# A change to a kernel

A Trainium2 kernel in raw Bass. Each change is traced through the code before it is run; then its result is given, and at the end why.

## The inputs

From the reference program:

~~~python
D_MODEL = 1024
BATCH = 1
SEQ = 1024
DEPTH = 2
DEC_BATCH = 8
DEC_SEQ = 4
PAST_LEN = 2048
PAGE_SIZE = 128
RET_HEADS = 4
RET_QK_DIM = D_MODEL // RET_HEADS
RET_V_DIM = 2 * RET_QK_DIM
RET_CHUNK = 128
SWA_HEAD_DIM = 64
SWA_Q_HEADS = D_MODEL // SWA_HEAD_DIM
SWA_KV_HEADS = 4
SWA_GROUP = SWA_Q_HEADS // SWA_KV_HEADS
WINDOW = 128
SWA_BLOCK = WINDOW
D_FF = 4 * D_MODEL
ROPE_THETA = 10000.0
EPS = 1e-6
NEG_INF = -1e30
N_RET = (DEPTH + 1) // 2
N_SWA = DEPTH // 2
kernel_name = "hybrid_retention_swa_sink_decoder_step"
_drawn_inputs = setup_inputs
def setup_inputs(seed: int = 0) -> dict:
    key = jax.random.key(seed)
    ks = jax.random.split(key, 16)
    f32 = jnp.float32
    nrm = lambda k, shape, scale: jax.random.normal(k, shape, f32) * scale
    L = min(WINDOW, PAST_LEN)
    ret_in = 2 * RET_HEADS * RET_QK_DIM + 2 * RET_HEADS * RET_V_DIM
    swa_in = (SWA_Q_HEADS + 2 * SWA_KV_HEADS) * SWA_HEAD_DIM
    return {
        "x_prompt": nrm(ks[0], (BATCH, SEQ, D_MODEL), 1.0),
        "x_sample": nrm(ks[1], (DEC_BATCH, DEC_SEQ, D_MODEL), 1.0),
        "state_ret": nrm(ks[2], (N_RET, DEC_BATCH, RET_HEADS, RET_QK_DIM, RET_V_DIM), 0.5),
        "cache_swa_k": nrm(ks[3], (N_SWA, DEC_BATCH, L, SWA_KV_HEADS, SWA_HEAD_DIM), 1.0),
        "cache_swa_v": nrm(ks[4], (N_SWA, DEC_BATCH, L, SWA_KV_HEADS, SWA_HEAD_DIM), 1.0),
        "norm_mix": 1.0 + nrm(ks[5], (DEPTH, D_MODEL), 0.1),
        "norm_ffn": 1.0 + nrm(ks[6], (DEPTH, D_MODEL), 0.1),
        "ret_w_in": nrm(ks[7], (N_RET, D_MODEL, ret_in), D_MODEL ** -0.5),
        "ret_w_out": nrm(ks[8], (N_RET, RET_HEADS * RET_V_DIM, D_MODEL), (RET_HEADS * RET_V_DIM) ** -0.5),
        "swa_w_qkv": nrm(ks[9], (N_SWA, D_MODEL, swa_in), D_MODEL ** -0.5),
        "swa_q_norm": 1.0 + nrm(ks[10], (N_SWA, SWA_HEAD_DIM), 0.1),
        "swa_k_norm": 1.0 + nrm(ks[11], (N_SWA, SWA_HEAD_DIM), 0.1),
        "swa_sinks": nrm(ks[12], (N_SWA, SWA_Q_HEADS), 1.0),
        "swa_w_o": nrm(ks[13], (N_SWA, SWA_Q_HEADS * SWA_HEAD_DIM, D_MODEL), (SWA_Q_HEADS * SWA_HEAD_DIM) ** -0.5),
        "ffn_w_up": nrm(ks[14], (DEPTH, D_MODEL, D_FF), D_MODEL ** -0.5),
        "ffn_w_down": nrm(ks[15], (DEPTH, D_FF, D_MODEL), D_FF ** -0.5),
    }
def setup_inputs(seed=0):
    import zlib
    import numpy as np
    out = dict(_drawn_inputs(seed))
    spreads = {}
    factors = {'swa_q_norm': 6.26, 'swa_sinks': 8.0}
    for name, (base, spread) in spreads.items():
        noise = np.random.default_rng([zlib.crc32(name.encode()), seed]).standard_normal(out[name].shape)
        drawn = base * np.exp(spread * noise) if base else spread * noise
        out[name] = __import__('jax').numpy.asarray(drawn.astype(out[name].dtype))
    for name, factor in factors.items():
        out[name] = (out[name] * factor).astype(out[name].dtype)
    return out
~~~

## The kernel

This version passes the check below. Parts that the changes do not touch are left out, as marked.

~~~python
import numpy as np
import concourse.bass as bass
from concourse import mybir
from contextlib import ExitStack
F32 = mybir.dt.float32
F32R = mybir.dt.float32r
ALU = mybir.AluOpType
ACT = mybir.ActivationFunctionType
AX = mybir.AxisListType
P = 128
D = 1024
SEQ = 1024
NB, NT = 8, 4
NS = NB * NT
TOK = SEQ + NS
TB, NTB = 352, 3
DT = D // P
RH, DK, DV = 4, 256, 512
CH = SEQ // P
PAST = 2048
WIN = 128
HD = 64
KVH = 4
NPAIR, GR = 2, 4
# ... lines 25 to 27 left out
NEG = -1e30
THETA = 10000.0
KG = 4
RING = 4
# ... lines 32 to 38 left out
N_SLABS = FFN1_SLAB + FFC * FFN_SLABS
RET_MT, FFN_MT, SWA_MT = 12 + DT, 4 + DT, 6 + DT
# ... lines 41 to 46 left out
C_ID, C_ONE, C_GAIN = 0, P, 2 * P
C_EPS = C_GAIN + 4 * DT
C_BM = C_EPS + 1
C_QN, C_KN, C_QX, C_KX = (C_BM + NB + i for i in range(4))
C_SINK = C_KX + 1
# ... lines 52 to 58 stand in the diff
    with ExitStack() as ctx:
        base = (nc.sbuf_base + 31) // 32 * 32
        def at(name, offset, shape, dt):
            return nc.alloc_sbuf_tensor_at(name, shape, dt, offset=base + offset)
        TT = TOK * 4
        o_x, o_hhi, o_hlo = 0, DT * TT, 2 * DT * TT
        o_ahi = 3 * DT * TT
# ... lines 66 to 71 left out
        o_work = (o_cst + 4 * C_N + 31) // 32 * 32
        x = at("x", o_x, [P, DT, TOK], F32)
        hhi = at("hhi", o_hhi, [P, DT, TOK], F32R)
        hlo = at("hlo", o_hlo, [P, DT, TOK], F32R)
# ... lines 76 to 80 left out
        rst = at("rst", o_rst, [P, TOK], F32)
        cst = at("cst", o_cst, [P, C_N], F32)
        ident = cst[:, C_ID:C_ID + P]
        ones = cst[:, C_ONE:C_ONE + P]
        eps = cst[:, C_EPS:C_EPS + 1]
# ... lines 86 to 92 left out
        o_r = o_v + (CH + 1) * DV * 4
        s_ret = at("s_ret", o_r, [P, 2, DV], F32)
        sc_t = at("sc_t", o_r + 4096, [P, 2, P], F32)
        k_tok = at("k_tok", o_r + 5120, [P, 2, DK], F32)
# ... lines 97 to 102 stand in the diff
        k4 = at("k4", o_r + 11072, [P, 2, 4, NS], F32)
        v4 = at("v4", o_ahi, [P, 4, 4, NS], F32)
        o_t = at("o_t", o_ahi, [P, 4, TOK], F32)
        tmp = at("tmp", o_alo, [P, 4, TOK], F32)
        s0 = at("s0", o_alo, [P, 4, 2, DV], F32)
        sq = at("sq", o_work, [P, 2, TOK], F32)
        ssum = at("ssum", o_work + 2 * TT, [P, TOK], F32)
        relu = at("relu", o_work + 4 * TT, [P, 2, TOK], F32)
        a2 = at("a2", o_work + 6 * TT, [P, 2, TOK], F32)
        q_a = at("q_a", o_work, [P, GR, TOK], F32)
        k_z = at("k_z", o_work + 4 * TT, [P, 2, TOK], F32)
        o_a = o_work + 6 * TT
        v_a = at("v_a", o_a, [P, CH + 1, P], F32)
        acst = at("acst", o_a + 4608, [P, A_N], F32)
        ast = at("ast", o_a + 4608 + 4 * A_N, [P, 96], F32)
        o_b = o_a + 4992 + 4 * A_N
        kc = at("kc", o_b, [P, NB, P], F32)
        vc = at("vc", o_b + 4096, [P, NB, P], F32)
        nk = at("nk", o_b + 8192, [P, 2, P], F32)
        vt_a = at("vt_a", o_b + 9216, [P, TOK], F32)
# ... lines 123 to 136 stand in the diff
        w_in = [sem(f"w_in{i}") for i in range(RING)]
        w_hi = sem("w_hi")
        w_lo = sem("w_lo")
        slab_used = sem("slab_used")
        mt_free = sem("mt_free")
# ... lines 142 to 144 left out
        h_hi = sem("h_hi")
# ... lines 146 to 154 stand in the diff
        dve_seq = sem("dve_seq")
# ... lines 156 to 180 left out
        ac_in = sem("ac_in")
# ... lines 182 to 191 stand in the diff
        nk_kept = sem("nk_kept")
# ... lines 193 to 195 left out
        kct_kept = sem("kct_kept")
# ... lines 197 to 220 left out
        def bank_set(m):
            return ps[:, 3 * (m % 2):3 * (m % 2) + NTB, 0:TB]
        def blocks(tile):
            return tile.rearrange("p (b t) -> p b t", b=NTB)
        HU = 2 * CH
        def turned(p, k):
# ... lines 227 to 232 stand in the diff
                for i in range(a, b):
# ... lines 234 to 281 left out
            sp.dma_start(acst[:, :], attn_consts).then_inc(ac_in, 16)
            for p in range(NPAIR):
# ... lines 284 to 287 left out
                feats = slice(2 * p * HD, (2 * p + 2) * HD)
                if p:
                    sp.wait_ge(os_done, p)
# ... lines 291 to 297 stand in the diff
                    sp.dma_start(vs_out[:, 0:WIN - NT, :], cache_v[:, NT:WIN, :]).then_inc(swa_out, 16)
                slabs(quad, 15, 19)
                sp.wait_ge(av_kept, 3 * (p + 1))
                sp.dma_start(vp_out[:, feats], v_a[:, CH - 1, :]).then_inc(swa_out, 16)
# ... lines 302 to 304 left out
                sp.wait_ge(nk_kept, 4 * (p + 1))
                sp.dma_start(kp_out[:, feats], nk[:, 0, :]).then_inc(swa_out, 16)
# ... lines 307 to 316 left out
            sp.wait_ge(swa_out, 16 * (2 + NPAIR * (2 + 2 * NB)))
# ... lines 318 to 321 left out
        def _(pool):
            def sum_squares(phase):
                for k in range(DT):
                    n = phase * DT + k
# ... lines 326 to 332 stand in the diff
                        pool.tensor_tensor(ssum[:, :], ssum[:, :], sq[:, k % 2, :], ALU.add).then_inc(sum_done, 1)
# ... lines 334 to 336 left out
            for p in range(NPAIR):
# ... lines 338 to 353 left out
        def _(act):
            def split(quad, a, b, last=N_SLABS):
                for i in range(a + LEAD, b + LEAD):
                    if isinstance(quad, int) and 4 * quad + i >= last:
                        continue
                    act.wait_ge(w_in[i % RING], 16 * (quad + i // RING + 1))
                    if not (isinstance(quad, int) and 4 * quad + i < RING):
                        act.wait_ge(slab_used, quad * 4 + (i - RING + 1))
                    act.copy(whi[:, i % RING, :], wraw[:, i % RING, :]).then_inc(w_hi, 1)
            def gain_x(k, phase):
                g = C_GAIN + phase * DT + k
                act.mul(hhi[:, k, :], x[:, k, :], cst[:, g:g + 1]).then_inc(h_hi, 1)
                n = phase * DT + k
# ... lines 367 to 378 stand in the diff
                act.wait_ge(x_in[k], 16)
                gain_x(k, 0)
            def keep_v(h, e):
                for half in range(2):
                    act.wait_ge(v_turned, h * 9 + (2 * e + half + 1))
                    act.copy(v_tok[:, 4 * half:4 * half + 4, e * P:(e + 1) * P],
                             ps[:, 6 + half, :].rearrange("p (c f) -> p c f", c=4)).then_inc(v_kept, 1)
# ... lines 386 to 390 left out
            def norm_o(h, c):
# ... lines 392 to 406 left out
                act.mul(o_tok[0:rows, :], ps[0:rows, bank, :], stat[0:rows, 3:4]).then_inc(o_kept, 1)
            def ret_head(h, first, last):
                quad = h * (RET_SLABS // 4)
# ... lines 410 to 416 stand in the diff
                    if e:
# ... lines 418 to 420 left out
                act.copy(v_smp[:, :], ps[:, 4, :]).then_inc(v_kept, 1)
# ... lines 422 to 439 left out
            def ffn(c, slab0, mt0, a0, up0, phase, next_phase):
                quad = c * (FFN_SLABS // 4) + slab0 // 4
                for m in range(4):
# ... lines 443 to 449 stand in the diff
                    act.wait_ge(a2_done, up + 1)
                    act.copy(ahi[:, m, :], a2[:, m % 2, :]).then_inc(a_hi, 1)
                for m in range(DT):
                    split(quad, 8 + m, 9 + m)
                    if next_phase is not None:
                        act.wait_ge(mt_free, c * FFN_MT + (mt0 + 4 + m + 1))
                        gain_x(m, next_phase)
            def mlp(slab0, mt0, a0, up0, phase, next_phase):
                ffn(0, slab0, mt0, a0, up0, phase, None)
                with act.Fori(1, FFC - 1) as c:
# ... lines 460 to 472 stand in the diff
                    for a, b in ((0, HD // 2), (HD // 2, 0)):
                        act.dma_start(zr[half + a:half + a + HD // 2, m % 2, :],
                                      z_a[half + b:half + b + HD // 2, m % 2, :]).then_inc(zr_in[m % 2], 16)
                act.activation(zz[:, :], z_a[:, m % 2, :], ACT.Square).then_inc(zz_done, 1)
            def exponentials(u, k):
                slot, lo = u % 4, P if k < 2 else 0
                st = 32 + 16 * slot
                act.wait_ge(m_ready, u + 1)
                for j in range(GR):
                    act.activation(p_a[:, slot, j, lo:], p_a[:, slot, j, lo:], ACT.Exp,
                                   bias=ast[:, st + j:st + j + 1], accum_out=ast[:, st + 4 + j:st + 5 + j]
                                   ).then_inc(p_done, 1)
                act.activation(ast[:, st + 8:st + 12], ast[:, st + 8:st + 12], ACT.Exp).then_inc(p_done, 1)
            def keep_out(u, k):
# ... lines 487 to 489 left out
                act.copy(q_a[rows, :, c * P:(c + 1) * P],
                         ps[rows, 6 + k % 2, :].rearrange("p (r t) -> p r t", r=GR)).then_inc(out_kept, 1)
            def pair(p):
# ... lines 493 to 512 stand in the diff
                    act.wait_ge(swa_out, 16 * (2 + p * (2 + 2 * NB)))
# ... lines 514 to 533 stand in the diff
                        keep_out(u - 2, k - 2)
                    if k + 1 < HU:
                        exponentials(u + 1, k + 1)
# ... lines 537 to 539 left out
                    act.copy(pt_a[:, u % 2, 1, :], ps[:, 5, :]).then_inc(pt1_kept, 1)
# ... lines 541 to 561 left out
        def _(dve):
            def split(quad, a, b, last=N_SLABS):
                for i in range(a + LEAD, b + LEAD):
                    if isinstance(quad, int) and 4 * quad + i >= last:
                        continue
                    dve.wait_ge(w_hi, quad * 4 + (i + 1))
                    dve.tensor_tensor(wlo[:, i % RING, :], wraw[:, i % RING, :], f32(whi[:, i % RING, :]),
                                      ALU.subtract).then_inc(w_lo, 1)
            def gain_x(k, phase):
                g = C_GAIN + phase * DT + k
# ... lines 572 to 581 stand in the diff
            def add_x(k, m, slab_end):
                dve.wait_ge(slab_used, slab_end)
                dve.tensor_tensor(blocks(x[:, k, :]), bank_set(m), blocks(x[:, k, :]), ALU.add).then_inc(mt_free, 1)
            split(0, -LEAD, 0)
            for k in range(DT):
                gain_x(k, 0)
            N_SEQ = 12 + (CH + 1) + 1 + 3 + 2
# ... lines 589 to 762 left out
            total = [RH * N_SEQ]
            def chain(ins):
                total[0] += 1
# ... lines 766 to 791 stand in the diff
                st = 32 + 16 * slot
                dve.wait_ge(s_done, u + 1)
                if k >= 4:
                    dve.wait_ge(pt_done, turned(p, k - 3))
                scores = ps[:, 2 * (k % 2):2 * (k % 2) + 2, :].rearrange("p b (j n) -> p (b j) n", j=2)
                mask = acst[:, A_MASK + lo:A_MASK + 2 * P].unsqueeze(1).to_broadcast([P, GR, 2 * P - lo])
                dve.scalar_tensor_tensor(out=p_a[:, slot, :, lo:], in0=scores[:, :, lo:], scalar=HD ** -0.5,
                                         in1=mask, op0=ALU.mult, op1=ALU.add).then_inc(s_kept, 1)
                dve.wait_ge(s_kept, u + 1)
                sink = cst[:, C_SINK + PH * p + GR * (k % 2):C_SINK + PH * p + GR * (k % 2) + GR]
                chain(dve.tensor_reduce(ast[:, st + 12:st + 16], p_a[:, slot, :, lo:], AX.X, ALU.max))
                chain(dve.tensor_tensor(ast[:, st + 4:st + 8], ast[:, st + 12:st + 16], sink, ALU.max))
                chain(dve.tensor_scalar(ast[:, st:st + 4], ast[:, st + 4:st + 8], -1.0, None, ALU.mult))
                dve.tensor_tensor(ast[:, st + 8:st + 12], ast[:, st:st + 4], sink, ALU.add).then_inc(m_ready, 1)
            def denominators(p, k):
                u = p * HU + k
                st = 32 + 16 * (u % 4)
                dve.wait_ge(p_done, 5 * (u + 1))
                chain(dve.tensor_tensor(ast[:, st + 4:st + 8], ast[:, st + 4:st + 8], ast[:, st + 8:st + 12], ALU.add))
# ... lines 811 to 817 stand in the diff
                                    q_a[part, :, SEQ:TOK].rearrange("p r (b t) -> p r b t", b=NB)
                                    ).then_inc(qbd_ready, 1)
                dve.wait_ge(sm_in, 16 * (p + 1))
# ... lines 821 to 827 stand in the diff
                dve.wait_ge(sas_kept, 3 * (p + 1))
                sink = cst[0:NS, C_SINKS + p:C_SINKS + p + 1]
                chain(dve.tensor_reduce(ast[0:NS, 0:8], sa[0:NS, :, :], AX.X, ALU.max))
                chain(dve.tensor_scalar(ast[0:NS, 8:16], ast[0:NS, 0:8], sink, -1.0, ALU.max, ALU.mult))
# ... lines 832 to 839 left out
            def sample_out(p):
                dve.wait_ge(os_done, p + 1)
                for s in range(2):
                    part = slice(HD * s, HD * (s + 1))
                    view = ps[part, 7, 0:NB * NS].rearrange("p (b n) -> p b n", b=NB)[:, :, 16 * s:16 * s + 16]
                    dve.tensor_copy(q_a[part, :, SEQ:TOK].rearrange("p r (b t) -> p r b t", b=NB),
                                    view.rearrange("p b (r t) -> p r b t", r=GR)).then_inc(os_kept, 1)
# ... lines 847 to 872 stand in the diff
                        dve.tensor_copy(pt_a[:, u % 2, 0, :], ps[:, 4, :]).then_inc(pt0_kept, 1)
                    if k == 1:
                        sample_out(p)
                for r in range(GR):
                    dve.wait_ge(a_hi, SWA_A + 4 * p + r + 1)
                    dve.tensor_tensor(alo[:, r, :], q_a[:, r, :], f32(ahi[:, r, :]), ALU.subtract).then_inc(a_lo, 1)
# ... lines 879 to 890 left out
        def _(pe):
# ... lines 892 to 899 left out
            def product(m, mt, quad, i0, n_slabs, hi, lo, k_ready=None, between=None):
                for s in range(n_slabs):
                    i = i0 + s
                    pe.wait_ge(w_lo, quad * 4 + (i + 1))
                    if s == 0 and not (isinstance(mt, int) and mt < 2):
                        pe.wait_ge(mt_free, mt - 1)
                    for k in range(KG):
                        if k_ready is not None:
                            pe.wait_ge(k_ready[0], k_ready[1] + (s * KG + k + 1))
                        mm = passes(m, i % RING, s, k, hi, lo, s == 0 and k == 0, s == n_slabs - 1 and k == KG - 1)
                    mm.then_inc(slab_used, 1)
                    if between is not None:
                        between(s)
            def products(m, mt, quad, i0, a0):
                for j in range(2):
                    pe.wait_ge(w_lo, quad * 4 + (i0 + j + 1))
                    pe.wait_ge(mt_free, mt + (j - 1))
# ... lines 917 to 921 left out
                for j in range(2):
# ... lines 923 to 936 stand in the diff
                    if e:
                        pe.wait_ge(v_kept, h * 9 + (2 * e + half - 1))
                    for c in range(4):
                        t = (4 * half + c) * P
                        mm = pe.transpose(ps[:, 6 + half, c * P:(c + 1) * P], tmp[:, e, t:t + P], ident)
                    mm.then_inc(v_turned, 1)
            def scores(h, c):
                i = h * (CH + 1) + c
                rows = NS if c == CH else P
                tok = slice(c * P, c * P + rows)
# ... lines 947 to 994 left out
            def sample_heads(h):
# ... lines 996 to 999 left out
                for b in range(NB):
# ... lines 1001 to 1004 left out
                    bank = 6 * (b % 2)
# ... lines 1006 to 1009 left out
                    for j in range(2):
                        mm = pe.matmul(ps[:, bank + j, :], k_sel[:, b, j * P:(j + 1) * P], v_smp[:, :],
                                       start=True, stop=True)
                    mm.then_inc(sts_done, 1)
# ... lines 1014 to 1016 left out
            def ret_head(h, first):
# ... lines 1018 to 1026 stand in the diff
                turn_v(h, 3)
                pe.wait_ge(four_ready, 2 * (h + 1))
                for e in range(4):
                    mm = pe.transpose(ps[:, 4, e * P:(e + 1) * P], v4[:, e, :, :].rearrange("p r t -> p (r t)"), ident)
                mm.then_inc(v_turned, 1)
# ... lines 1032 to 1046 left out
            def ffn(c, slab0, mt0, a0, phase):
                quad = c * (FFN_SLABS // 4) + slab0 // 4
# ... lines 1049 to 1075 stand in the diff
                for half in range(2):
                    for b in range(4):
                        mm = pe.transpose(ps[:, 6 + half, b * P:(b + 1) * P], kc[:, 4 * half + b, :], ident)
                    mm.then_inc(kct_done, 1)
            def sample_scores(p):
                pe.wait_ge(qbd_ready, 2 * (p + 1))
# ... lines 1082 to 1090 stand in the diff
                pe.wait_ge(sa_ready, p + 1)
                for b in range(NB):
                    pe.transpose(ps[:, 7, b * NS:(b + 1) * NS], sa[0:NS, b, 0:P], ident[0:NS, 0:NS])
                for b in range(NB, 2 * NB):
                    mm = pe.transpose(ps[0:NS, 7, b * NS:(b + 1) * NS], sa[0:NS, b - NB, P:KEYS],
                                      ident[0:NS, 0:NS])
                mm.then_inc(pts_done, 1)
            def sample_out(p):
                pe.wait_ge(pts_kept, 2 * (p + 1))
                for b in range(NB):
                    out = ps[:, 7, b * NS:(b + 1) * NS]
                    pe.matmul(out, vc[:, b, :], pts[:, 0, b, :], start=True, stop=False)
                    mm = pe.matmul(out, v_a[0:NS, CH, :], pts[0:NS, 1, b, :], start=False, stop=True)
                mm.then_inc(os_done, 1)
            def block_scores(p, k):
                u, c, s = p * HU + k, k // 2, k % 2
                if k >= 2:
                    pe.wait_ge(s_kept, u - 1)
                lo = P if c == 0 else 0
                keys = slice((c - 1) * P + lo, (c + 1) * P)
                for r in range(GR):
                    col = (r % 2) * 2 * P
                    mm = pe.matmul(ps[:, 2 * s + r // 2, col + lo:col + 2 * P], q_a[:, r, c * P:(c + 1) * P],
                                   k_z[:, s, keys], start=True, stop=True)
                mm.then_inc(s_done, 1)
# ... lines 1116 to 1126 left out
            def block_out(p, k):
# ... lines 1128 to 1134 left out
                for t in range(0 if c else 1, 2):
                    mm = pe.matmul(ps[:, 6 + s, :], v_a[:, c - 1 + t, :], pt_a[:, u % 2, t, :],
                                   start=(t == 0 or c == 0), stop=(t == 1))
                mm.then_inc(pv_done, 1)
            def pair(p):
                n = SWA_SLAB + p * SWA_SLABS
                mt = SWA_MT0 + p * SWA_MT
# ... lines 1142 to 1176 stand in the diff
                    elif k == 1:
# ... lines 1178 to 1191 left out
    half = [np.arange(0, D // 2), np.arange(D // 2, D)]
# ... lines 1193 to 1215 left out
    half = width // 2
    inv = np.float32(THETA) ** (-np.arange(half, dtype=np.float32) / np.float32(half))
# ... lines 1218 to 1220 left out
def _constants():
# ... lines 1222 to 1229 left out
    scale = DK ** -0.5
# ... lines 1231 to 1237 left out
    cols[:, C_BM:C_BM + NB] = np.tile(seq, 4)[:, None] == np.arange(NB)
    masks = np.zeros((RH, P, P + NS), np.float32)
    for h in range(RH):
        masks[h, :, :P] = np.where(i[None, :] >= i[:, None], np.exp(-(i + 1.0) * lg[h])[:, None] * scale, 0.0)
# ... lines 1242 to 1248 stand in the diff
    s_mask = np.full((NS, NB, KEYS), NEG, np.float32)
    d = tq[:, None] + WIN - np.arange(WIN)[None, :]
    s_mask[:, :, :WIN] = np.where((d >= 0) & (d < WIN), 0.0, NEG)[:, None, :]
    for b in range(NB):
        for j in range(NT):
            s_mask[tq >= j, b, WIN + NT * b + j] = 0.0
# ... lines 1255 to 1263 left out
    cols, masks, decays, attn, s_mask, tables, attn_tables = _constants()
    gains = [inputs["norm_mix"][0], inputs["norm_ffn"][0], inputs["norm_mix"][1], inputs["norm_ffn"][1]]
    for phase, g in enumerate(gains):
# ... lines 1267 to 1302 left out
~~~

## The check

Each version is built for the chip and then run in the instruction-level simulator with its race detector on. The run must end, and the outputs must be finite and agree with the reference within bounds. A version can fail by a data race, a semaphore race, a deadlock, NaN or inf, wrong values, a read of memory that it has not written, or a refusal by the build. The simulator fills memory that was never written with NaN and refuses most reads of bytes that still belong to an earlier tile.

## Change 1, to the kernel above

~~~diff
--- before.py
+++ after.py
@@ -52,7 +52,7 @@
 C_SINKS = C_SINK + NPAIR * PH
 C_N = C_SINKS + NPAIR
 H_QDEC, H_KDEC, H_CDEC, H_QDS, H_KDS, H_CDS = range(6)
-A_BO, A_MASK, A_N = 0, P, P + 2 * P
+A_SEL, A_MASK, A_N = 0, 2, 2 + 2 * P
 KEYS = WIN + NS
 def trunk(nc, xT, weights, tables, attn_tables, consts, ret_masks, ret_decays, attn_consts, sample_mask,
           state_in, cache_k, cache_v, yT, state_p, kp_out, vp_out, state_s, ks_out, vs_out):
@@ -97,6 +97,8 @@
         o_tok = at("o_tok", o_r + 7168, [P, DV], F32)
         hmask = at("hmask", o_r + 9216, [P, P + NS], F32)
         stat = at("stat", o_r + 9856, [P, 4], F32)
+        inv = at("inv", o_r + 12096, [P, 2, 18], F32)
+        wide = at("wide", o_work + 6 * TT, [P, 18, HD], F32)
         hc = at("hc", o_r + 9888, [P, 6], F32)
         k_smp = at("k_smp", o_r + 9920, [P, DK], F32R)
         sc_smp = at("sc_smp", o_r + 10944, [P, NS], F32R)
@@ -123,14 +125,13 @@
         z_a = at("z_a", o_ahi, [P, 2, TOK], F32)
         zz = at("zz", o_ahi + 2 * TT, [P, TOK], F32)
         zr = at("zr", o_ahi + 3 * TT, [P, 2, TOK], F32)
-        nr = at("nr", o_ahi + 5 * TT, [P, TOK], F32)
         atab = at("atab", o_ahi + 6 * TT, [P, 2, TOK], F32)
         p_a = at("p_a", o_ahi, [P, 4, GR, 2 * P], F32)
         pt_a = at("pt_a", o_ahi + 16384, [P, 2, 2, GR * P], F32)
         sa = at("sa", o_ahi + 24576, [P, NB, KEYS], F32)
         q_bd = at("q_bd", o_ahi + 29696, [P, NB, NS], F32)
         pts = at("pts", o_ahi + 30720, [P, 2, NB, NS], F32)
-        bones = acst[:, A_BO:A_BO + P]
+        head_sel = acst[:, A_SEL:A_SEL + 2]
         ps = ctx.enter_context(nc.psum_tensor("ps", [P, 8, 512], F32))
         def sem(name):
             return ctx.enter_context(nc.semaphore(name))
@@ -146,9 +147,13 @@
         h_lo = sem("h_lo")
         sq_done = sem("sq_done")
         sum_done = sem("sum_done")
-        ssq_done = sem("ssq_done")
-        rst_sq = sem("rst_sq")
+        msum_done = sem("msum_done")
+        root_done = sem("root_done")
+        inv_done = sem("inv_done")
+        wide_done = sem("wide_done")
+        spread_done = sem("spread_done")
         rst_done = sem("rst_done")
+        zq_done = sem("zq_done")
         a2_done = sem("a2_done")
         a_hi = sem("a_hi")
         a_lo = sem("a_lo")
@@ -182,10 +187,7 @@
         zz_done = sem("zz_done")
         zr_in = [sem(f"zr_in{i}") for i in range(2)]
         zs_done = sem("zs_done")
-        hsum_done = sem("hsum_done")
-        hroot_done = sem("hroot_done")
         kz_zero = sem("kz_zero")
-        qk_ready = sem("qk_ready")
         av_turned = sem("av_turned")
         av_kept = sem("av_kept")
         nk_done = sem("nk_done")
@@ -227,6 +229,16 @@
             return p * (2 * HU - 2) + (k if k < 2 else 2 * k - 2)
         def f32(ap):
             return ap.bitcast(F32)
+        PARTS = ((6, slice(0, SEQ // 2)), (7, slice(SEQ // 2, SEQ)), (6, slice(SEQ, TOK)))
+        def norm_use(phase):
+            return phase if phase < 3 else phase + 5 * NPAIR
+        def tile_use(p, m):
+            return 3 + 5 * p + m
+        def wide_part(part):
+            bank, tok = PARTS[part]
+            return ps[:, bank, P - NS:P] if part == 2 else ps[:, bank, :]
+        def kept_before(p):
+            return 18 * p
         @block.sync
         def _(sp):
             def slabs(quad, a, b):
@@ -291,7 +303,7 @@
                 sp.dma_start(kc[:, :, :], cache_k[:, :, feats].rearrange("b k f -> k b f")).then_inc(kc_in, 16)
                 sp.dma_start(vc[:, :, :], cache_v[:, :, feats].rearrange("b k f -> k b f")).then_inc(kc_in, 16)
                 slabs(quad, 4, 15)
-                sp.wait_ge(qk_ready, 6 * (p + 1))
+                sp.wait_ge(zq_done, kept_before(p + 1))
                 sp.dma_start(sa[0:NS, :, :], sample_mask).then_inc(sm_in, 16)
                 if p == 0:
                     sp.dma_start(ks_out[:, 0:WIN - NT, :], cache_k[:, NT:WIN, :]).then_inc(swa_out, 16)
@@ -326,7 +338,7 @@
                     pool.wait_ge(sq_done, n + 1)
                     if k == 0:
                         if phase:
-                            pool.wait_ge(ssq_done, phase)
+                            pool.wait_ge(msum_done, norm_use(phase - 1) + 1)
                         pool.tensor_copy(ssum[:, :], sq[:, 0, :]).then_inc(sum_done, 1)
                     else:
                         pool.wait_ge(sum_done, n)
@@ -367,12 +379,10 @@
                 if n >= 2:
                     act.wait_ge(sum_done, n - 1)
                 act.activation(sq[:, k % 2, :], x[:, k, :], ACT.Square).then_inc(sq_done, 1)
-            def norm(phase):
-                act.wait_ge(ssq_done, phase + 1)
-                if phase:
-                    act.wait_ge(rst_done, phase)
-                act.activation(blocks(rst[:, :]), ps[:, 3:6, 0:TB], ACT.Sqrt, bias=eps, scale=1.0 / D
-                               ).then_inc(rst_sq, 1)
+            def roots(i, width):
+                act.wait_ge(msum_done, i + 1)
+                act.activation(inv[:, 0, :], ps[:, 7, 0:18], ACT.Sqrt, bias=eps, scale=1.0 / width
+                               ).then_inc(root_done, 1)
             split(0, -LEAD, 0)
             act.wait_ge(c_in, 16)
             for k in range(DT):
@@ -410,7 +420,7 @@
                 mt = h * RET_MT
                 split(quad, 0, 2)
                 if first:
-                    norm(0)
+                    roots(norm_use(0), D)
                 split(quad, 2, 8)
                 for e in range(4):
                     split(quad, 8 + 2 * e, 10 + 2 * e)
@@ -443,7 +453,7 @@
                     up = c * 4 + (up0 + m)
                     split(quad, 2 * m, 2 * m + 2)
                     if m == 0 and phase is not None:
-                        norm(phase)
+                        roots(norm_use(phase), D)
                     act.wait_ge(mt_free, c * FFN_MT + (mt0 + m + 1))
                     act.wait_ge(a_lo, c * 4 + (a0 + m - 1))
                     act.activation(a2[:, m % 2, :], relu[:, m % 2, :], ACT.Square).then_inc(a2_done, 1)
@@ -460,13 +470,6 @@
                     ffn(c, slab0, mt0, a0, up0, None, None)
                 ffn(FFC - 1, slab0, mt0, a0, up0, None, next_phase)
             mlp(FFN0_SLAB, FFN0_MT, FFN0_A, 0, 1, 2)
-            def head_roots(p, m, t):
-                i = 5 * p + m
-                act.wait_ge(hsum_done, 3 * i + t + 1)
-                if t == 0 and i:
-                    act.wait_ge(qk_ready, 6 * p + m if m else 6 * p)
-                act.activation(nr[:, t * TB:(t + 1) * TB], ps[:, 6 + t % 2, 0:TB], ACT.Sqrt, bias=eps,
-                               scale=1.0 / HD).then_inc(hroot_done, 1)
             def square_head(p, m):
                 act.wait_ge(mt_free, SWA_MT0 + p * SWA_MT + m + 1)
                 for half in range(0, P, HD):
@@ -493,20 +496,20 @@
                 quad = (SWA_SLAB + p * SWA_SLABS) // 4
                 for m in range(6):
                     split(quad, 2 * m, 2 * m + 1)
+                    if m > 1:
+                        roots(tile_use(p, m - 1), HD)
+                    elif m == 1 and p:
+                        roots(tile_use(p, 0), HD)
+                    split(quad, 2 * m + 1, 2 * m + 2)
                     if m == 0:
-                        split(quad, 1, 2)
-                        if p == 0:
-                            norm(2)
-                    else:
-                        head_roots(p, m - 1, 0)
-                        head_roots(p, m - 1, 1)
-                        split(quad, 2 * m + 1, 2 * m + 2)
-                        head_roots(p, m - 1, 2)
-                    if m == 1:
                         for half in range(2):
                             act.wait_ge(kct_done, 2 * p + half + 1)
                             act.copy(kc[:, 4 * half:4 * half + 4, :],
                                      ps[:, 6 + half, :].rearrange("p (b f) -> p b f", b=4)).then_inc(kct_kept, 1)
+                        if p == 0:
+                            roots(norm_use(2), D)
+                    elif m == 1 and p == 0:
+                        roots(tile_use(0, 0), HD)
                     if m < 5:
                         square_head(p, m)
                 if p:
@@ -514,20 +517,20 @@
                 for half in range(2):
                     act.wait_ge(av_turned, 3 * p + half + 1)
                     act.copy(v_a[:, 4 * half:4 * half + 4, :],
-                             ps[:, 6 + half, :].rearrange("p (c f) -> p c f", c=4)).then_inc(av_kept, 1)
+                             ps[:, half, :].rearrange("p (c f) -> p c f", c=4)).then_inc(av_kept, 1)
                 act.wait_ge(av_turned, 3 * p + 3)
-                act.copy(v_a[0:NS, CH, :], ps[0:NS, 4, 0:P]).then_inc(av_kept, 1)
+                act.copy(v_a[0:NS, CH, :], ps[0:NS, 2, 0:P]).then_inc(av_kept, 1)
                 act.wait_ge(nk_done, p + 1)
                 for s in range(2):
                     col, f = s * P + s * HD, slice(s * HD, (s + 1) * HD)
-                    act.copy(nk[:, 0, f], ps[:, 5, col:col + HD]).then_inc(nk_kept, 1)
-                    act.copy(nk[0:NS, 1, f], ps[0:NS, 5, 2 * P + col:2 * P + col + HD]).then_inc(nk_kept, 1)
+                    act.copy(nk[:, 0, f], ps[:, 3, col:col + HD]).then_inc(nk_kept, 1)
+                    act.copy(nk[0:NS, 1, f], ps[0:NS, 3, 2 * P + col:2 * P + col + HD]).then_inc(nk_kept, 1)
+                exponentials(p * HU, 0)
                 act.wait_ge(sa_max, p + 1)
                 for b in range(NB):
                     act.activation(sa[0:NS, b, :], sa[0:NS, b, :], ACT.Exp, bias=ast[0:NS, 8 + b:9 + b],
                                    accum_out=ast[0:NS, 16 + b:17 + b]).then_inc(sa_exp, 1)
                 act.activation(ast[0:NS, 24:32], ast[0:NS, 24:32], ACT.Exp).then_inc(sa_exp, 1)
-                exponentials(p * HU, 0)
                 for k in range(HU):
                     u = p * HU + k
                     if k >= 2:
@@ -572,10 +575,21 @@
                 dve.wait_ge(h_hi, phase * DT + k + 1)
                 dve.scalar_tensor_tensor(out=hlo[:, k, :], in0=x[:, k, :], scalar=cst[:, g:g + 1],
                                          in1=f32(hhi[:, k, :]), op0=ALU.mult, op1=ALU.subtract).then_inc(h_lo, 1)
+            def inverses(i):
+                dve.wait_ge(root_done, i + 1)
+                dve.reciprocal(inv[:, 1, :], inv[:, 0, :]).then_inc(inv_done, 1)
+                if i:
+                    dve.wait_ge(spread_done, 3 * i)
+                dve.wait_ge(inv_done, i + 1)
+                dve.tensor_copy(wide[:, :, :], inv[:, 1, :].unsqueeze(2).to_broadcast([P, 18, HD])
+                                ).then_inc(wide_done, 1)
             def norm(phase):
-                dve.wait_ge(rst_sq, phase + 1)
-                dve.reciprocal(rst[:, :], rst[:, :]).then_inc(rst_done, 1)
-                dve.wait_ge(rst_done, phase + 1)
+                i = norm_use(phase)
+                inverses(i)
+                for part, (bank, tok) in enumerate(PARTS):
+                    dve.wait_ge(spread_done, 3 * i + part + 1)
+                    dve.tensor_copy(rst[:, tok], wide_part(part)).then_inc(rst_done, 1)
+                dve.wait_ge(rst_done, 3 * (phase + 1))
             def read_normed(m, slab_end, out):
                 dve.wait_ge(slab_used, slab_end)
                 dve.tensor_tensor(blocks(out), bank_set(m), blocks(rst[:, :]), ALU.mult).then_inc(mt_free, 1)
@@ -766,26 +780,27 @@
                 ins.then_inc(dve_seq, 1)
                 dve.wait_ge(dve_seq, total[0])
             def rope_head(p, m):
-                i = 5 * p + m
                 z = z_a[:, m % 2, :]
                 gain, gain_x = (C_QN, C_QX) if m < GR else (C_KN, C_KX)
-                dve.wait_ge(hroot_done, 3 * i + 3)
-                dve.reciprocal(nr[:, :], nr[:, :]).then_inc(dve_seq, 1)
-                total[0] += 1
-                dve.wait_ge(zz_done, i + 1)
-                dve.wait_ge(zs_done, i + 1)
+                dve.wait_ge(zz_done, 5 * p + m + 1)
+                dve.wait_ge(zs_done, 5 * p + m + 1)
                 if m == 0:
                     dve.wait_ge(tab_in, 48 * RH + 16 * (p + 1))
                 chain(dve.scalar_tensor_tensor(out=z, in0=z, scalar=cst[:, gain:gain + 1], in1=atab[:, 0, :],
                                                op0=ALU.mult, op1=ALU.mult))
                 chain(dve.scalar_tensor_tensor(out=z, in0=zr[:, m % 2, :], scalar=cst[:, gain_x:gain_x + 1], in1=z,
                                                op0=ALU.mult, op1=ALU.add))
+            def finish_head(p, m, part):
+                tok = PARTS[part][1]
+                dve.wait_ge(spread_done, 3 * tile_use(p, m) + part + 1)
                 if m < GR:
-                    dve.tensor_tensor(q_a[:, m, :], z, nr[:, :], ALU.mult).then_inc(qk_ready, 1)
+                    dve.tensor_tensor(q_a[:, m, tok], z_a[:, m % 2, tok], wide_part(part), ALU.mult
+                                      ).then_inc(zq_done, 1)
                 else:
                     for s in range(2):
-                        part = slice(HD * s, HD * (s + 1))
-                        dve.tensor_tensor(k_z[part, s, :], z[part, :], nr[part, :], ALU.mult).then_inc(qk_ready, 1)
+                        half = slice(HD * s, HD * (s + 1))
+                        dve.tensor_tensor(k_z[half, s, tok], z_a[half, m % 2, tok], wide_part(part)[half], ALU.mult
+                                          ).then_inc(zq_done, 1)
             def scale_scores(p, k):
                 u = p * HU + k
                 slot, lo = u % 4, P if k < 2 else 0
@@ -811,7 +826,7 @@
                 dve.reciprocal(ast[:, st + 12:st + 16], ast[:, st + 4:st + 8]).then_inc(den_ready, 1)
             def sample_scores(p):
                 chain(dve.memset(q_bd[:, :, :], 0.0))
-                dve.wait_ge(qk_ready, 6 * p + 4)
+                dve.wait_ge(zq_done, kept_before(p) + 3 * GR)
                 for s in range(2):
                     part = slice(HD * s, HD * (s + 1))
                     dve.tensor_copy(q_bd[part, :, 16 * s:16 * s + 16].rearrange("p b (r t) -> p r b t", r=GR),
@@ -821,7 +836,7 @@
                 dve.wait_ge(sas_done, p + 1)
                 for k in range(3):
                     nb = min(3, NB - 3 * k)
-                    view = ps[0:NS, k, 0:nb * KEYS].rearrange("p (b n) -> p b n", b=nb)
+                    view = ps[0:NS, 4 + k, 0:nb * KEYS].rearrange("p (b n) -> p b n", b=nb)
                     dve.scalar_tensor_tensor(out=sa[0:NS, 3 * k:3 * k + nb, :], in0=view, scalar=HD ** -0.5,
                                              in1=sa[0:NS, 3 * k:3 * k + nb, :], op0=ALU.mult, op1=ALU.add
                                              ).then_inc(sas_kept, 1)
@@ -847,26 +862,43 @@
             def pair(p):
                 n = SWA_SLAB + p * SWA_SLABS
                 quad = n // 4
+                if p == 0:
+                    for s in range(2):
+                        dve.memset(k_z[HD * (1 - s):HD * (2 - s), s, :], 0.0).then_inc(kz_zero, 1)
                 for m in range(6):
-                    split(quad, 2 * m, 2 * m + 2)
-                    if p == 0 and m == 0:
+                    split(quad, 2 * m, 2 * m + 1)
+                    early = p or m > 1
+                    if m and early:
+                        inverses(tile_use(p, m - 1))
+                    split(quad, 2 * m + 1, 2 * m + 2)
+                    if m == 0 and p == 0:
                         norm(2)
-                        for s in range(2):
-                            dve.memset(k_z[HD * (1 - s):HD * (2 - s), s, :], 0.0).then_inc(kz_zero, 1)
+                    if m > 2 or m == 2 and p:
+                        finish_head(p, m - 2, 2)
+                    if m == 2 and p == 0:
+                        for part in range(3):
+                            finish_head(0, 0, part)
+                    if m and early:
+                        rope_head(p, m - 1)
                     read_normed(m, n + 2 * m + 2, z_a[:, m % 2, :] if m < 5 else vt_a[:, :])
-                    if m:
-                        rope_head(p, m - 1)
+                    if m and early:
+                        finish_head(p, m - 1, 0)
+                        finish_head(p, m - 1, 1)
+                    elif m:
+                        inverses(tile_use(0, 0))
+                        rope_head(0, 0)
+                finish_head(p, 4, 2)
+                scale_scores(p, 0)
                 sample_scores(p)
-                scale_scores(p, 0)
+                scale_scores(p, 1)
                 sample_probs(p)
-                scale_scores(p, 1)
                 denominators(p, 0)
                 for k in range(HU):
                     u = p * HU + k
+                    if k + 2 < HU:
+                        scale_scores(p, k + 2)
                     if k + 1 < HU:
                         denominators(p, k + 1)
-                    if k + 2 < HU:
-                        scale_scores(p, k + 2)
                     if k >= 2:
                         dve.wait_ge(pt_done, turned(p, k) + 1)
                         dve.wait_ge(pv_done, u - 1)
@@ -923,14 +955,26 @@
                     passes(m + j, (i0 + j) % RING, 0, KG - 1, ahi, alo, False, True).then_inc(slab_used, 1)
                 for j in range(2, DT):
                     product(m + j, mt + j, quad, i0 + j, 1, ahi, alo)
-            def norm(phase, mt):
-                pe.wait_ge(sum_done, (phase + 1) * DT)
-                if phase:
-                    pe.wait_ge(mt_free, mt - 1)
-                for t in range(NTB):
-                    mm = pe.matmul(ps[:, 3 + t, 0:TB], ones, ssum[:, t * TB:(t + 1) * TB], start=True, stop=True)
-                mm.then_inc(ssq_done, 1)
-                pe.wait_ge(rst_sq, phase + 1)
+            def mean_squares(i, squares, select):
+                for c in range(CH + 1):
+                    t = min(c * P, TOK - P)
+                    mm = pe.matmul(ps[:, 7, 2 * c:2 * c + 2], squares[:, t:t + P], select, start=True, stop=True)
+                mm.then_inc(msum_done, 1)
+            def spread(i, part):
+                pe.wait_ge(wide_done, i + 1)
+                for c in ((0, 1, 2, 3), (4, 5, 6, 7), (8,))[part]:
+                    mm = pe.transpose(ps[:, PARTS[part][0], c % 4 * P:(c % 4 + 1) * P],
+                                      wide[:, 2 * c:2 * c + 2, :].rearrange("p s f -> p (s f)"), ident)
+                mm.then_inc(spread_done, 1)
+            def norm(phase, step):
+                if step < 0:
+                    pe.wait_ge(sum_done, (phase + 1) * DT)
+                    mean_squares(norm_use(phase), ssum, ones[:, 0:2])
+                elif step == 0:
+                    spread(norm_use(phase), 0)
+                    spread(norm_use(phase), 1)
+                    pe.wait_ge(rst_done, 3 * phase + 1)
+                    spread(norm_use(phase), 2)
             def turn_v(h, e):
                 pe.wait_ge(mt_free, h * RET_MT + (4 + e + 1))
                 for half in range(2):
@@ -1018,9 +1062,10 @@
                 quad = h * (RET_SLABS // 4)
                 mt = h * RET_MT
                 for m in range(8):
-                    product(m, mt + m, quad, 2 * m, 2, hhi, hlo, (h_lo, 0) if first and m == 0 else None)
+                    product(m, mt + m, quad, 2 * m, 2, hhi, hlo, (h_lo, 0) if first and m == 0 else None,
+                            (lambda step: norm(0, step)) if first and m == 1 else None)
                     if first and m == 0:
-                        norm(0, 0)
+                        norm(0, -1)
                     if m > 4:
                         turn_v(h, m - 5)
                 pe.wait_ge(mt_free, mt + 8)
@@ -1049,27 +1094,45 @@
                 mt = c * FFN_MT + mt0
                 for m in range(4):
                     first = m == 0 and phase is not None
-                    product(m, mt + m, quad, 2 * m, 2, hhi, hlo, (h_lo, phase * DT) if first else None)
+                    product(m, mt + m, quad, 2 * m, 2, hhi, hlo, (h_lo, phase * DT) if first else None,
+                            (lambda step: norm(phase, step)) if phase is not None and m == 1 else None)
                     if first:
-                        norm(phase, mt + 1)
+                        norm(phase, -1)
                 products(4, mt + 4, quad, 8, c * 4 + a0)
             def mlp(slab0, mt0, a0, phase):
                 ffn(0, slab0, mt0, a0, phase)
                 with pe.Fori(1, FFC) as c:
                     ffn(c, slab0, mt0, a0, None)
             mlp(FFN0_SLAB, FFN0_MT, FFN0_A, 1)
-            def head_sums(p, m):
-                i = 5 * p + m
-                def between(s):
-                    pe.wait_ge(zz_done, i + 1)
-                    for t in ((0, 1), (2,))[s]:
-                        if t == 2:
-                            pe.wait_ge(hroot_done, 3 * i + 1)
-                        elif t == 0 and m:
-                            pe.wait_ge(hroot_done, 3 * i)
-                            pe.wait_ge(kct_kept, 2 * (p + 1))
-                        pe.matmul(ps[:, 6 + t % 2, 0:TB], bones, zz[:, t * TB:(t + 1) * TB], start=True, stop=True
-                                  ).then_inc(hsum_done, 1)
+            def tile_squares(p, m):
+                if m == 0 and p == 0:
+                    pe.wait_ge(rst_done, 9)
+                elif m == 0:
+                    pe.wait_ge(kct_kept, 2 * (p + 1))
+                pe.wait_ge(zz_done, 5 * p + m + 1)
+                mean_squares(tile_use(p, m), zz, head_sel)
+            def spread_tile(p, m, part):
+                if part == 2:
+                    pe.wait_ge(zq_done, kept_before(p) + (3 * m + 1 if m < GR else 3 * m + 2))
+                spread(tile_use(p, m), part)
+            def heads_rms(p, m):
+                def between(step):
+                    if step == 0:
+                        if m == 1 and p == 0:
+                            norm(2, 0)
+                            return
+                        if m == 2 and p == 0:
+                            spread_tile(p, 0, 0)
+                            spread_tile(p, 0, 1)
+                        if m > 1:
+                            spread_tile(p, m - 2, 2)
+                            pe.wait_ge(zq_done, kept_before(p) + 3 * (m - 2) + 2)
+                        tile_squares(p, m - 1)
+                    elif m == 1 and p == 0:
+                        tile_squares(p, 0)
+                    else:
+                        spread_tile(p, m - 1, 0)
+                        spread_tile(p, m - 1, 1)
                 return between
             def turn_cache(p):
                 pe.wait_ge(kc_in, 32 * (p + 1))
@@ -1082,9 +1145,9 @@
                 pe.wait_ge(kct_kept, 2 * (p + 1))
                 for b in range(NB):
                     col = (b % 3) * KEYS
-                    pe.matmul(ps[0:NS, b // 3, col:col + P], q_bd[:, b, :], kc[:, b, :], start=True, stop=True)
+                    pe.matmul(ps[0:NS, 4 + b // 3, col:col + P], q_bd[:, b, :], kc[:, b, :], start=True, stop=True)
                     for s in range(2):
-                        mm = pe.matmul(ps[0:NS, b // 3, col + P:col + KEYS], q_bd[:, b, :], k_z[:, s, SEQ:TOK],
+                        mm = pe.matmul(ps[0:NS, 4 + b // 3, col + P:col + KEYS], q_bd[:, b, :], k_z[:, s, SEQ:TOK],
                                        start=(s == 0), stop=(s == 1))
                 mm.then_inc(sas_done, 1)
             def sample_turn(p):
@@ -1142,35 +1205,34 @@
                 for m in range(6):
                     first = p == 0 and m == 0
                     product(m, mt + m, n // 4, 2 * m, 2, hhi, hlo, (h_lo, 2 * DT) if first else None,
-                            head_sums(p, m - 1) if m else None)
-                    if first:
-                        norm(2, mt + 1)
-                    if m == 1:
-                        pe.wait_ge(hroot_done, 15 * p + 3)
+                            heads_rms(p, m) if m else None)
+                    if m == 0:
                         turn_cache(p)
+                        if first:
+                            pe.wait_ge(kct_kept, 2)
+                            norm(2, -1)
                 pe.wait_ge(mt_free, mt + 6)
-                pe.wait_ge(hroot_done, 15 * (p + 1))
                 for half in range(2):
                     for c in range(4):
                         t = (4 * half + c) * P
-                        mm = pe.transpose(ps[:, 6 + half, c * P:(c + 1) * P], vt_a[:, t:t + P], ident)
+                        mm = pe.transpose(ps[:, half, c * P:(c + 1) * P], vt_a[:, t:t + P], ident)
                     mm.then_inc(av_turned, 1)
-                pe.transpose(ps[0:NS, 4, 0:P], vt_a[:, SEQ:TOK], ident).then_inc(av_turned, 1)
-                pe.wait_ge(qk_ready, 6 * (p + 1))
+                pe.transpose(ps[0:NS, 2, 0:P], vt_a[:, SEQ:TOK], ident).then_inc(av_turned, 1)
+                spread_tile(p, 4, 2)
+                pe.wait_ge(av_kept, 3 * (p + 1))
+                pe.wait_ge(zq_done, kept_before(p + 1))
+                block_scores(p, 0)
                 for s in range(2):
-                    pe.transpose(ps[:, 5, s * P:(s + 1) * P], k_z[:, s, SEQ - P:SEQ], ident)
-                    mm = pe.transpose(ps[0:NS, 5, (2 + s) * P:(3 + s) * P], k_z[:, s, SEQ:TOK], ident)
+                    pe.transpose(ps[:, 3, s * P:(s + 1) * P], k_z[:, s, SEQ - P:SEQ], ident)
+                    mm = pe.transpose(ps[0:NS, 3, (2 + s) * P:(3 + s) * P], k_z[:, s, SEQ:TOK], ident)
                 mm.then_inc(nk_done, 1)
                 sample_scores(p)
+                pe.wait_ge(nk_kept, 4 * (p + 1))
+                block_scores(p, 1)
                 pe.wait_ge(sas_kept, 3 * (p + 1))
-                block_scores(p, 0)
-                block_scores(p, 1)
                 for k in range(HU):
                     if k + 2 < HU:
                         block_scores(p, k + 2)
-                    if k == 0:
-                        pe.wait_ge(nk_kept, 4 * (p + 1))
-                        pe.wait_ge(av_kept, 3 * (p + 1))
                     turn_probs(p, k)
                     if k == 0:
                         sample_turn(p)
@@ -1242,7 +1304,7 @@
         own = (seq[:, None] == seq[None, :]) & (t[None, :] >= t[:, None])
         masks[h, :, P:] = np.tile(np.where(own, np.exp(-(t + 1.0) * lg[h])[:, None] * scale, 0.0), (4, 1))
     attn = np.zeros((P, A_N), np.float32)
-    attn[:, A_BO:A_BO + P] = (i[:, None] // HD) == (i[None, :] // HD)
+    attn[:, A_SEL:A_SEL + 2] = (i[:, None] // HD) == np.arange(2)
     d = i[:, None] + P - np.arange(2 * P)[None, :]
     attn[:, A_MASK:] = np.where((d >= 0) & (d < WIN), 0.0, NEG)
     tq = np.arange(NS) % NT
~~~

### Trace

1. Hunks in order.
   - Constants: `A_SEL, A_MASK, A_N = 0, 2, 2 + 2 * P`, so `acst` shrinks from 384 to 258 columns.
   - SBUF: adds `inv` (`o_r + 12096`, 144 bytes) and `wide` (`o_work + 6 * TT`, 4608 bytes). `nr` goes, and `head_sel` replaces `bones`.
   - Semaphores: adds `msum_done`, `root_done`, `inv_done`, `wide_done`, `spread_done`, `zq_done`. `ssq_done`, `rst_sq`, `hsum_done`, `hroot_done`, `qk_ready` go.
   - Helpers: `PARTS` uses banks 6, 7, 6; adds `norm_use`, `tile_use`, `wide_part`, `kept_before`.
   - SP and Pool: waits renamed to `zq_done` and `msum_done`.
   - ACT: `roots` reads bank 7, columns 0:18. The `pair` order changes, and `v_a`/`nk` copies now come from banks 0, 1, 2, 3.
   - DVE: adds `inverses`, new `norm`, `finish_head`; `pair` is reordered; sample scores come from banks 4 to 6.
   - PE: adds `mean_squares`, `spread`, `norm(phase, step)`, `heads_rms`; the tail of `pair` is reordered.
   - Host: `attn[:, A_SEL:A_SEL + 2]` is a head selector.

2. Space. `k4` starts at `o_r + 11072` and holds 2·4·32·4 = 1024 bytes, so it ends at 12096, where `inv` begins. The growth is 144 bytes at most. The offsets behind `o_v` and `o_cst` are left out, so no total can be formed.

3. Arithmetic of the new norm. `t = min(c * P, TOK - P)` gives 0..896 for c = 0..7 by 128, and 928 for c = 8. Each matmul writes [128 tokens, 2] at columns 2c:2c+2 of bank 7, 18 columns in all. `wide[:, 2c:2c+2, :]` is [128 tokens, 128 features], and its transpose is [features, tokens]. For c = 8, tokens 1024..1055 are the last 32 columns, and `wide_part(2)` reads `P - NS:P` = 96:128. With `ones[:, 0:2]` both columns are the full sum; with `head_sel` they are the two heads' sums. Each group starts and stops in one matmul, so clearing the bank's bits loses no partial sum. Values close.

4. Phase 0, uses counted from 0. PE product 0, then `norm(0, -1)`: `msum_done` = 1. ACT `roots(0)`: `root_done` = 1. DVE `inverses(0)`: `wide_done` = 1. PE product 1, after its first slab: `spread` parts 0 and 1, then `rst_done` ≥ 1, then part 2 into bank 6. DVE copies part 0 after `spread_done` ≥ 1, which releases part 2. Does PE reach that slab before DVE finishes the norm? It needs `w_lo` for slab 2, which the `split` calls ahead of the norm supply for any LEAD ≥ 1; the constant itself is left out. No cycle shows here. Bank 6 is rewritten only after its copy, and bank 7 is read by ACT before `wide_done` permits its overwrite.

5. Phase 1. `norm_use(1)` = 1, so the waits are `msum_done` 2, `root_done` 2, `spread_done` 4..6. `wide` lies under `a2`. ACT writes `a2` only after `mt_free` for m = 0, which DVE increments after `norm`, hence after all three spreads. That closes.

6. Pair 0, m = 0. PE runs product 0, `turn_cache(0)` into banks 6 and 7, waits `kct_kept` 2, then `norm(2, -1)`: `msum_done` = 3. ACT copies both cache halves and then calls `roots(2)`: `root_done` = 3. DVE enters `norm(2)` after both splits. PE m = 1, step 0 calls `norm(2, 0)` and returns; `rst_done` reaches 9. DVE `read_normed(0)` follows, and ACT `square_head(0, 0)` gives `zz_done` 1.

7. Pair 0, m = 1. PE step 1 takes `elif m == 1 and p == 0: tile_squares(0, 0)`: `rst_done` ≥ 9 and `zz_done` ≥ 1 hold, so `msum_done` = 4. ACT `roots(tile_use(0, 0))` has i = 3 and `root_done` = 4. DVE has `early` false, so it does `read_normed(1)`, then the `elif m:` branch: `inverses(3)` (`wide_done` = 4) and `rope_head(0, 0)`. No `finish_head` runs in this trip, so `zq_done` is still 0.

8. Pair 0, m = 2, the point where the special start joins the steady pattern. Do the three engines' waits admit an order?
   - PE, step 0: `spread_tile(p, 0, 0)` and `spread_tile(p, 0, 1)` pass, since `wide_done` is 4. Next `spread_tile(p, m - 2, 2)` is `spread_tile(0, 0, 2)`, which executes `pe.wait_ge(zq_done, kept_before(p) + 3 * m + 1)` with inner m = 0: a wait for `zq_done` ≥ 1. `tile_squares(0, 1)` stands after that and after a second wait for `zq_done` ≥ 2.
   - ACT: `roots(tile_use(0, 1))` has i = 4 and waits `msum_done` ≥ 5. Three norms plus tile 0 make only 4; the fifth increment is `tile_squares(0, 1)`.
   - DVE: after `split(quad, 4, 5)`, `early` is true, so `inverses(tile_use(0, 1))` runs first: `dve.wait_ge(root_done, 5)`. The loop `for part in range(3): finish_head(0, 0, part)` comes later in the same trip.

   `zq_done` is incremented only in `finish_head`. So DVE waits for ACT's fifth root, ACT waits for PE's fifth mean square, PE waits for `zq_done` 1, and the increment is queued on DVE behind its own wait. The first part needs only `spread_done` 10, which PE has produced, but an in-order engine cannot pass its blocked instruction. The cycle closes on every schedule.

9. Could a count make this looser? `inverses(4)` waits 4 + 1 = 5, and `root_done` rises once per `roots` call: uses 0, 1, 2, 3 give 4. `norm_use(3)` is 13, so it adds nothing before. No slack.

10. The steady trip for contrast, m = 3: PE waits `zq_done` ≥ 4 and then 5. `finish_head(0, 1, 0)` and `(0, 1, 1)` run at the end of DVE's m = 2, giving 3 + 2 = 5 before `inverses(tile_use(0, 2))`. That order works, so the fault belongs to the p = 0, m = 2 join only.

11. Tail of the pair. `wide` and `v_a` start at the same byte. `spread_tile(p, 4, 2)` reads `wide[:, 16:18, :]`, bytes 4096 to 4608, which are `v_a[:, CH, :]`. PE issues it after the `av_turned` transposes, while ACT writes `v_a[0:NS, CH, :]` on `av_turned` 3p + 3 alone. No printed wait orders that write after the read: a data race. Likewise, in pair 1 `inverses` writes `wide` with no printed DVE wait on `swa_out`, though the `vp_out` DMA reads `v_a[:, CH - 1, :]`. Both lie beyond the point of step 8.

12. Weighing. The wait cycle at pair 0, m = 2 is certain and is met before the end of pair 0. The races at `v_a` are real but would only be reached afterwards. The forecast is a hang: DVE on `root_done` 5, ACT on `msum_done` 5, PE on `zq_done` 1.

Verdict before the run: it deadlocks (chance of passing: 3 in 100).

### Result

The version was refused by the build.

~~~text
AssertionError: SBUF tensor ast_89 offset=212744 not aligned to 32
  line 1357, in kernel: trunk(nc, *args)
  line 119, in trunk: ast = at("ast", o_a + 4608 + 4 * A_N, [P, 96], F32)
  line 62, in at: return nc.alloc_sbuf_tensor_at(name, shape, dt, offset=base + offset)
~~~

## Trying a fix

The build refuses `ast` at byte 212744, a total that already includes `base`: 212744 = 32 · 6648 + 8. `ast` starts at `o_a + 4608 + 4 * A_N`. Before the change `A_N` was 384, so `4 * A_N` was 1536, a multiple of 32. The new `A_SEL, A_MASK, A_N = 0, 2, 2 + 2 * P` makes it 258, thus 1032 bytes, 8 past a multiple. `o_b = o_a + 4992 + 4 * A_N` carries the same 8 into `kc`, `vc`, `nk` and `vt_a`. A repair must make `A_N` a multiple of 8. Starting the mask at column 8 does so at the source, since the host fills `attn[:, A_MASK:]` with exactly `2 * P` columns. The faults named in steps 8 and 11 stand behind this refusal, so their lines are mended too, together with an unordered reuse of bank 6 beside them.

~~~diff
--- before.py
+++ after.py
@@ -53,5 +53,5 @@
 C_N = C_SINKS + NPAIR
 H_QDEC, H_KDEC, H_CDEC, H_QDS, H_KDS, H_CDS = range(6)
-A_SEL, A_MASK, A_N = 0, 2, 2 + 2 * P
+A_SEL, A_MASK, A_N = 0, 8, 8 + 2 * P
 KEYS = WIN + NS
 def trunk(nc, xT, weights, tables, attn_tables, consts, ret_masks, ret_decays, attn_consts, sample_mask,
@@ -586,4 +586,6 @@
             def norm(phase):
                 i = norm_use(phase)
+                if phase == 3:
+                    dve.wait_ge(swa_out, 16 * (2 + NPAIR * (2 + 2 * NB)))
                 inverses(i)
                 for part, (bank, tok) in enumerate(PARTS):
@@ -869,4 +871,11 @@
                     split(quad, 2 * m, 2 * m + 1)
                     early = p or m > 1
+                    if m > 2 or m == 2 and p:
+                        finish_head(p, m - 2, 2)
+                    if m == 2 and p == 0:
+                        for part in range(3):
+                            finish_head(0, 0, part)
+                    if m == 1 and p:
+                        dve.wait_ge(swa_out, 16 * (2 + p * (2 + 2 * NB)))
                     if m and early:
                         inverses(tile_use(p, m - 1))
@@ -874,9 +883,4 @@
                     if m == 0 and p == 0:
                         norm(2)
-                    if m > 2 or m == 2 and p:
-                        finish_head(p, m - 2, 2)
-                    if m == 2 and p == 0:
-                        for part in range(3):
-                            finish_head(0, 0, part)
                     if m and early:
                         rope_head(p, m - 1)
@@ -1218,6 +1222,6 @@
                         mm = pe.transpose(ps[:, half, c * P:(c + 1) * P], vt_a[:, t:t + P], ident)
                     mm.then_inc(av_turned, 1)
+                spread_tile(p, 4, 2)
                 pe.transpose(ps[0:NS, 2, 0:P], vt_a[:, SEQ:TOK], ident).then_inc(av_turned, 1)
-                spread_tile(p, 4, 2)
                 pe.wait_ge(av_kept, 3 * (p + 1))
                 pe.wait_ge(zq_done, kept_before(p + 1))
~~~

`4 * A_N` becomes 1056, 33 times 32, and the attention area stays smaller than before the change. `finish_head` now runs before `inverses`, which breaks the cycle and orders the bank 6 read before the next spread. The spread of tile 4 precedes the third `av_turned`, and the `swa_out` waits guard `wide` against `v_a` reads by DMA. The left-out `o_v`, on which the room for `inv` rests, and the left-out `LEAD` and waits remain the risk. Chance of passing: 66 in 100.

The patched version passed the check.

The run confirms the patch as a whole, not on a chip. It cures the fault: the offset moves. No hunk was tested alone. A multiple of 8 for `A_N` was one repair and not the only one: rounding the offset of `ast` and `o_b` up to 32 would also have aligned these tensors. The two `swa_out` waits, guesses at left-out lines, and the earlier `finish_head(p, m - 2, 2)` may order more than needed. `inverses` now waits for that part, an overlap given up; a `zq_done` wait in `spread_tile` for part 0 could order bank 6 instead.

## Why change 1 failed

The rule that decides the case is in the build's message: an SBUF tensor placed at a given offset with `alloc_sbuf_tensor_at`, called as `at` calls it here, must start on a multiple of 32 bytes. In the passing kernel the attention constants were three blocks of `P` columns, a whole number of such steps, so the unrounded offsets behind `acst` were safe without any rounding of their own. The other terms, `o_a`, 4608 and 4992, are multiples of 32 too, so only `4 * A_N` could break the alignment.

On a chip. The build refuses this version, so no program exists and nothing reaches a chip.

The trace in hindsight. Step 2 went wrong. It treated space only as a total and ended at "no total can be formed", though step 1 had already noted the narrower `acst`. It never carried that width into the offset of `ast`. The printed `// 32 * 32` roundings of `base` and `o_work` hinted at the granularity, as did other printed offsets, such as `hc` at `o_r + 9888`, which is 309·32.

The wait cycle of step 8 was never run. The patched version moves the three `finish_head` calls before `inverses`, so it lacks that cycle. It also removes the first race of step 11, by issuing `spread_tile(p, 4, 2)` before the last `av_turned`. For the second, pair 1 against the `vp_out` DMA, it adds a wait on `swa_out`; whether a left-out line already ordered the two is open, and no run shows that race. Step 12's word that it is real is therefore not borne out.

Step 10 holds for the wait cycle, which belongs to the join at m = 2, but its words "That order works" overlook bank 6 in the steady trips. `spread_tile(p, m - 1, 0)` writes bank 6 with no wait for `finish_head(p, m - 2, 2)`, which reads that bank after `inverses(tile_use(p, m - 1))` in the failing version. The patched version puts that read before `inverses`, so `wide_done` orders the write behind it. Step 12 ranked run-time faults although the build comes first.

To carry over. When a change alters a width constant that later tensor offsets are computed from, recompute each of those offsets modulo 32 before tracing any semaphore.
